# A change to a kernel

A Trainium2 kernel in Tile for eight cores. Each change is traced through the code before it is run; then its result is given, and at the end why.

## The reference

~~~python
import jax, jax.numpy as jnp
from jax import lax
import numpy as np
D_MODEL = 1024
BATCH = 1
SEQ = 512
DEPTH = 1
PLE_DIM = 256
CONV_WIDTH = 1024
CONV_K = 3
N_HEADS = 4
QK_DIM = 1024
V_DIM = 2048
DK = QK_DIM // N_HEADS
DV = V_DIM // N_HEADS
CHUNK = 64
EPS = 1e-6
SPLIT_SIZES = (CONV_WIDTH, CONV_WIDTH, CONV_WIDTH, CONV_WIDTH,
               QK_DIM, QK_DIM, V_DIM, V_DIM, V_DIM, N_HEADS, N_HEADS,
               D_MODEL, D_MODEL)
N_IN = sum(SPLIT_SIZES)
SPLIT_POINTS = tuple(int(s) for s in np.cumsum(SPLIT_SIZES)[:-1])
kernel_name = "hybrid_shortconv_mlstm_gated_merge"
def rmsnorm(x, g):
    xf = x.astype(jnp.float32)
    y = xf * lax.rsqrt(jnp.mean(xf * xf, axis=-1, keepdims=True) + EPS)
    return (y * g.astype(jnp.float32)).astype(x.dtype)
def causal_short_conv(u, w, b):
    s = u.shape[1]
    up = jnp.pad(u, ((0, 0), (CONV_K - 1, 0), (0, 0)))
    y = up[:, 0:s] * w[0]
    for j in range(1, CONV_K):
        y = y + up[:, j:j + s] * w[j]
    return y + b
def mlstm_chunkwise(q, k, v, i_raw, f_raw):
    bsz, s = q.shape[0], q.shape[1]
    nc = s // CHUNK
    f32 = jnp.float32
    def to_chunks(t):
        return t.astype(f32).reshape(bsz, nc, CHUNK, N_HEADS, -1).transpose(1, 0, 3, 2, 4)
    def gate_chunks(t):
        return t.astype(f32).reshape(bsz, nc, CHUNK, N_HEADS).transpose(1, 0, 3, 2)
    qc = to_chunks(q) * (DK ** -0.5)
    kc = to_chunks(k)
    vc = to_chunks(v)
    lic = gate_chunks(i_raw)
    lfc = jax.nn.log_sigmoid(gate_chunks(f_raw))
    mask = jnp.tril(jnp.ones((CHUNK, CHUNK), dtype=bool))
    def step(carry, xs):
        c_st, n_st, m_st = carry
        qq, kk, vv, li, lf = xs
        bcum = jnp.cumsum(lf, axis=-1)
        dmat = bcum[..., :, None] - bcum[..., None, :] + li[..., None, :]
        dmat = jnp.where(mask, dmat, -jnp.inf)
        a = bcum + m_st[..., None]
        m_row = jnp.maximum(a, jnp.max(dmat, axis=-1))
        sc = jnp.einsum('bhld,bhsd->bhls', qq, kk) * jnp.exp(dmat - m_row[..., None])
        inter = jnp.exp(a - m_row)
        num = (jnp.einsum('bhls,bhsv->bhlv', sc, vv)
               + inter[..., None] * jnp.einsum('bhld,bhdv->bhlv', qq, c_st))
        den = jnp.sum(sc, axis=-1) + inter * jnp.einsum('bhld,bhd->bhl', qq, n_st)
        h = num / jnp.maximum(jnp.abs(den), jnp.exp(-m_row))[..., None]
        b_last = bcum[..., -1]
        g = b_last[..., None] - bcum + li
        m_new = jnp.maximum(b_last + m_st, jnp.max(g, axis=-1))
        w = jnp.exp(g - m_new[..., None])
        decay = jnp.exp(b_last + m_st - m_new)
        c_new = decay[..., None, None] * c_st + jnp.einsum('bhsd,bhsv->bhdv', kk * w[..., None], vv)
        n_new = decay[..., None] * n_st + jnp.einsum('bhs,bhsd->bhd', w, kk)
        return (c_new, n_new, m_new), h
    init = (jnp.zeros((bsz, N_HEADS, DK, DV), f32),
            jnp.zeros((bsz, N_HEADS, DK), f32),
            jnp.full((bsz, N_HEADS), -jnp.inf, f32))
    _, hs = lax.scan(step, init, (qc, kc, vc, lic, lfc))
    return hs.transpose(1, 0, 3, 2, 4).reshape(bsz, s, N_HEADS, DV)
def setup_float32(seed: int = 0) -> dict:
    key = jax.random.key(0)
    ks = jax.random.split(key, 16)
    nrm = jax.random.normal
    f32 = jnp.float32
    x = nrm(ks[0], (BATCH, SEQ, D_MODEL), f32)
    p = nrm(ks[1], (DEPTH, BATCH, SEQ, PLE_DIM), f32)
    g_mix = 1.0 + 0.02 * nrm(ks[2], (DEPTH, D_MODEL), f32)
    w_in = nrm(ks[3], (DEPTH, D_MODEL, N_IN), f32) * D_MODEL ** -0.5
    conv_w = nrm(ks[4], (DEPTH, CONV_K, CONV_WIDTH), f32) * CONV_K ** -0.5
    conv_b = 0.02 * nrm(ks[5], (DEPTH, CONV_WIDTH), f32)
    w_a_out = nrm(ks[6], (DEPTH, CONV_WIDTH, D_MODEL), f32) * CONV_WIDTH ** -0.5
    gb_noise = 0.1 * nrm(ks[7], (DEPTH, 2 * N_HEADS), f32)
    f_offset = jnp.concatenate([jnp.zeros((N_HEADS,), f32), jnp.linspace(3.0, 6.0, N_HEADS, dtype=f32)])
    b_gates = gb_noise + f_offset
    g_head = 1.0 + 0.02 * nrm(ks[8], (DEPTH, V_DIM), f32)
    w_b_out = nrm(ks[9], (DEPTH, V_DIM, D_MODEL), f32) * V_DIM ** -0.5
    w_o = nrm(ks[10], (DEPTH, D_MODEL, D_MODEL), f32) * D_MODEL ** -0.5
    g_ple = 1.0 + 0.02 * nrm(ks[11], (DEPTH, D_MODEL), f32)
    w_ple_gate = nrm(ks[12], (DEPTH, D_MODEL, D_MODEL), f32) * D_MODEL ** -0.5
    w_ple = nrm(ks[13], (DEPTH, PLE_DIM, D_MODEL), f32) * PLE_DIM ** -0.5
    g_final = 1.0 + 0.02 * nrm(ks[14], (D_MODEL,), f32)
    return {"x": x, "p": p, "g_mix": g_mix, "w_in": w_in, "conv_w": conv_w,
            "conv_b": conv_b, "w_a_out": w_a_out, "b_gates": b_gates,
            "g_head": g_head, "w_b_out": w_b_out, "w_o": w_o, "g_ple": g_ple,
            "w_ple_gate": w_ple_gate, "w_ple": w_ple, "g_final": g_final}
def reference_float32(x, p, g_mix, w_in, conv_w, conv_b, w_a_out, b_gates, g_head,
              w_b_out, w_o, g_ple, w_ple_gate, w_ple, g_final):
    bsz, s = x.shape[0], x.shape[1]
    for l in range(DEPTH):
        hn = rmsnorm(x, g_mix[l])
        proj = jnp.einsum('bsd,de->bse', hn, w_in[l])
        (xa, ba, ca, za, q, k, v, o, zb, ig, fg, ga, gb) = jnp.split(proj, SPLIT_POINTS, axis=-1)
        ya = ba * causal_short_conv(ca * xa, conv_w[l], conv_b[l])
        ya = jnp.einsum('bsc,cd->bsd', ya * jax.nn.silu(za), w_a_out[l])
        ig = ig + b_gates[l, :N_HEADS]
        fg = fg + b_gates[l, N_HEADS:]
        hb = mlstm_chunkwise(q.reshape(bsz, s, N_HEADS, DK), k.reshape(bsz, s, N_HEADS, DK),
                             v.reshape(bsz, s, N_HEADS, DV), ig, fg)
        hb = rmsnorm(hb, g_head[l].reshape(N_HEADS, DV)).reshape(bsz, s, V_DIM).astype(x.dtype)
        yb = jax.nn.sigmoid(o) * hb * jax.nn.silu(zb)
        yb = jnp.einsum('bsv,vd->bsd', yb, w_b_out[l])
        merged = jax.nn.sigmoid(ga) * ya + jax.nn.sigmoid(gb) * yb
        x = x + jnp.einsum('bsd,de->bse', merged, w_o[l])
        gate = jax.nn.sigmoid(jnp.einsum('bsd,de->bse', rmsnorm(x, g_ple[l]), w_ple_gate[l]))
        x = x + gate * jnp.einsum('bsp,pd->bsd', p[l], w_ple[l])
    return rmsnorm(x, g_final)
_drawn_inputs = setup_float32
def setup_float32(seed=0):
    import zlib
    import numpy as np
    out = dict(_drawn_inputs(seed))
    spreads = {}
    factors = {'g_mix': 4.185,
     'conv_b': 44.696,
     'g_head': 64.0,
     'g_ple': 64.0,
     'g_final': 8.251,
     'p': 8.0,
     'w_ple_gate': 8.0,
     'w_ple': 8.0}
    for name, (base, spread) in spreads.items():
        noise = np.random.default_rng([zlib.crc32(name.encode()), seed]).standard_normal(out[name].shape)
        drawn = base * np.exp(spread * noise) if base else spread * noise
        out[name] = __import__('jax').numpy.asarray(drawn.astype(out[name].dtype))
    for name, factor in factors.items():
        out[name] = (out[name] * factor).astype(out[name].dtype)
    return out
def setup_inputs():
    return {k: jnp.asarray(v).astype(jnp.bfloat16) for k, v in setup_float32(0).items()}
def reference(**inputs):
    out = reference_float32(**{k: v.astype(jnp.float32) for k, v in inputs.items()})
    return jax.tree.map(lambda v: v.astype(jnp.bfloat16), out)
~~~

## The kernel

This version passes the check below.

~~~python
import math
from contextlib import ExitStack
import concourse.bass as bass
from concourse import mybir
from concourse.libnrt import PhysicalAddress, get_dma_mask_from_physical, logical_to_physical_core_id
F32 = mybir.dt.float32
F16 = mybir.dt.float16
BF16 = mybir.dt.bfloat16
ACT = mybir.ActivationFunctionType
OP = mybir.AluOpType
AX = mybir.AxisListType
ALL = ("core_a", "core_b", "hbm")
PAIRS = ("core_a", "core_b")
S, D, KB, TB, TL = 512, 1024, 8, 4, 64
EPS = 1e-6
NF = 12
NWARM = 11
OFF = dict(xa=0, ba=1024, ca=2048, za=3072, q=4096, k=5120, v=6144, o=8192, zb=10240,
           gates=12288, ga=12296, gb=13320)
def peer(arm, r):
    phys = logical_to_physical_core_id(arm.logical - arm.logical % 8 + r, arm.node_id_4, trn_type="TRN2")
    return PhysicalAddress.from_phys(phys), get_dma_mask_from_physical(int(arm) % 128, phys)
def send(cc, sem, arm, r, dst, src):
    pa, mask = peer(arm, r)
    cc.remote_dma(dst, src, remote_sem=sem, pid=pa.pnc, routing_id=pa.rid, dma_engine_mask=mask)
def input_shard_spec():
    return {
        "p": (None, None, ALL, None),
        "conv_w": (None, None, PAIRS),
        "conv_b": (None, PAIRS),
        "g_head": (None, ALL),
    }
def kernel(tc, ins, outs):
    nc = tc.nc
    pe, dve, act, pool, sp = nc.tensor, nc.vector, nc.scalar, nc.gpsimd, nc.sync
    ET = mybir.EngineType
    out = outs[0]
    win = ins["w_in"][0].rearrange("(k p) n -> p k n", p=128)
    ALLC = [list(range(8))]
    def after(later, earlier):
        tc.add_manual_dep(later.ins, earlier.ins.name,
                          mybir.DependencyInfo(mybir.DependencyClass.Sync, mybir.DependencyReason.DATA),
                          reason="load order")
    with ExitStack() as st:
        cp = st.enter_context(tc.sbuf_pool(name="const", bufs=1))
        wp = st.enter_context(tc.sbuf_pool(name="wts", bufs=1))
        bp = st.enter_context(tc.sbuf_pool(name="big", bufs=1))
        kp = st.enter_context(tc.sbuf_pool(name="work", bufs=2))
        pp = st.enter_context(tc.psum_pool(name="psum", bufs=8))
        st.enter_context(tc.manual_schedule(engines={ET.PE, ET.SP, ET.DVE, ET.Activation}))
        w1 = ExitStack()
        w1p = w1.enter_context(tc.sbuf_pool(name="w1", bufs=1))
        def psum(shape=(128, 512), dt=F32):
            return pp.tile(list(shape), dt, name="ps", tag="ps")
        def ft(nm, shape=(128, S)):
            return kp.tile(list(shape), F32, name=nm, tag="f", bufs=NF)
        u_snd = bp.tile([128, 8, 2, TL], BF16, name="u_snd")
        u_rcv = bp.tile([128, 8, 2, TL], BF16, name="u_rcv")
        ya_snd = bp.tile([128, 8, TL], BF16, name="ya_snd")
        ya_rcv = bp.tile([128, 8, TL], BF16, name="ya_rcv")
        sg_snd = bp.tile([128, 8, 2, TL], BF16, name="sg_snd")
        sg_rcv = bp.tile([128, 8, 2, TL], BF16, name="sg_rcv")
        st_snd = bp.tile([128, TB], F32, name="st_snd")
        st_rcv = bp.tile([128, 8, TB], F32, name="st_rcv")
        o_snd = bp.tile([TL, D], BF16, name="o_snd")
        yx = bp.tile([128, 2, S], BF16, name="yx")
        yx_rcv = bp.tile([128, S], BF16, name="yx_rcv")
        qk = bp.tile([128, 2, 2, S], F16, name="qk")
        cst = ExitStack()
        cc = cst.enter_context(tc.collective(replica_groups=ALLC, sems=6,
                                            shared_outs=[qk[:], yx_rcv[:], u_rcv[:], ya_rcv[:], sg_rcv[:], st_rcv[:]]))
        xt = w1p.tile([128, TB, D], BF16, name="xt")
        gmx = cp.tile([8, 128], BF16, name="gmx")
        for tb in range(TB):
            sp.dma_start(out=xt[:, tb, :], in_=ins["x"][0, tb * 128:(tb + 1) * 128, :])
            if tb == 0:
                sp.dma_start(out=gmx[:], in_=ins["g_mix"][0].rearrange("(a b) -> a b", b=128))
        act.preload_act_table_set("natural_log_exp_and_others")
        def index(eng):
            pid = eng.partition_id()
            return pid, (pid >> 1).with_bounds(min_val=0, max_val=3), (pid & 1).with_bounds(min_val=0, max_val=1)
        pid, hd, par = index(sp)
        _, _, par_act = index(act)
        loads = []
        def chain(ins_, depth):
            if len(loads) >= depth:
                after(ins_, loads[-depth])
            loads.append(ins_)
        wv = w1p.tile([128, KB, 264], BF16, name="wv")
        sp.dma_start(out=wv[:, :, 0:256], in_=win[:, :, bass.ds(OFF["v"] + pid * 256, 256)])
        sp.dma_start(out=wv[:, :, 256:264], in_=win[:, :, OFF["gates"]:OFF["gates"] + 8])
        bgb = cp.tile([128, 8], BF16, name="bgb")
        sp.dma_start(out=bgb[:], in_=ins["b_gates"][0:1, :].to_broadcast([128, 8]))
        def load_w(nm, off, n):
            w = w1p.tile([128, KB, n], BF16, name="w_" + nm)
            chain(sp.dma_start(out=w[:], in_=win[:, :, bass.ds(off, n)]), 4)
            return w
        wqk = load_w("qk", OFF["q"] + par * 1024 + hd * 256, 256)
        wo_ = load_w("o", OFF["o"] + pid * 256, 256)
        wzb = load_w("zb", OFF["zb"] + pid * 256, 256)
        vecs = cp.tile([128, 128], BF16, name="vecs")
        dve.memset(vecs[:], 0.0)
        sp.dma_start(out=vecs[0:8, :], in_=ins["g_ple"][0].rearrange("(a b) -> a b", b=128))
        sp.dma_start(out=vecs[8:14, :], in_=ins["conv_w"][0].rearrange("c (b p) -> (c b) p", p=128))
        sp.dma_start(out=vecs[14:16, :], in_=ins["conv_b"][0].rearrange("(b p) -> b p", p=128))
        sp.dma_start(out=vecs[16:18, :], in_=ins["g_head"][0].rearrange("(a b) -> a b", b=128))
        sp.dma_start(out=vecs[18:26, :], in_=ins["g_final"][:].rearrange("(a b) -> a b", b=128))
        GPLE, CW, GH, GF = 0, 8, 16, 18
        wc1 = load_w("c1", par * OFF["za"] + hd * 256, 256)
        wc2 = load_w("c2", ((pid + 1) & 1) * 1024 + (hd * 256 + 1024), 256)
        wgg = load_w("gg", OFF["ga"] + par * 1024 + hd * 256, 256)
        pown = cp.tile([TL, 256], BF16, name="pown")
        sp.dma_start(out=pown[:], in_=ins["p"][0, 0])
        wple = wp.tile([128, 2, D], BF16, name="wple")
        chain(sp.dma_start(out=wple[:], in_=ins["w_ple"][0].rearrange("(k p) n -> p k n", p=128)), 3)
        def load_full(nm, src, kb):
            w = wp.tile([128, kb, D], BF16, name="f_" + nm)
            v = src.rearrange("(k p) n -> p k n", p=128)
            for i in range(kb):
                chain(sp.dma_start(out=w[:, i, :], in_=v[:, i, :]), 4)
            return w
        wb = load_full("wb", ins["w_b_out"][0], 16)
        wa = load_full("wa", ins["w_a_out"][0], 8)
        wo = load_full("wo", ins["w_o"][0], 8)
        wg = load_full("wg", ins["w_ple_gate"][0], 8)
        warm = cp.tile([128, 512], BF16, name="warm")
        dve.memset(warm[:], 0.0)
        nhalf = cp.tile([128, 4], F32, name="nhalf")
        dve.memset(nhalf[:], -0.5)
        def ident(dt, nm):
            t = cp.tile([128, 128], dt, name=nm)
            dve.memset(t[:], 0.0)
            pool.affine_select(out=t[:], in_=t[:], compare_op=OP.not_equal, fill=1.0, base=0,
                               pattern=[[-1, 128]], channel_multiplier=1)
            return t
        idb = ident(BF16, "idb")
        id16 = ident(F16, "id16")
        id32 = ident(F32, "id32")
        mask = cp.tile([128, 128], F32, name="mask")
        dve.memset(mask[:], 0.0)
        pool.affine_select(out=mask[:], in_=mask[:], compare_op=OP.is_ge, fill=-1e30, base=0,
                           pattern=[[1, 128]], channel_multiplier=-1)
        tri = cp.tile([128, 128], F32, name="tri")
        dve.memset(tri[:], 1.0)
        pool.affine_select(out=tri[:], in_=tri[:], compare_op=OP.is_ge, fill=0.0, base=0,
                           pattern=[[1, 128]], channel_multiplier=-1)
        ones32 = cp.tile([128, 512], F32, name="ones32")
        dve.memset(ones32[:], 1.0)
        onesb = cp.tile([128, 128], BF16, name="onesb")
        dve.memset(onesb[:], 1.0)
        epsc = cp.tile([128, 1], F32, name="epsc")
        dve.memset(epsc[:], EPS)
        ups = [kp.tile([128, S + 2], F32, name="ups%d" % b, bufs=1) for b in range(2)]
        for b in range(2):
            dve.memset(ups[b][:, 0:2], 0.0)
        ctab = cp.tile([128, 2, 9], F32, name="ctab")
        dve.memset(ctab[:], 0.0)
        dve.memset(ctab[:, 1, 4:6], 0.5)
        dve.memset(ctab[:, 1, 8:9], 0.5)
        _, hd_dve, par_dve = index(dve)
        wps = psum()
        def warmup(n):
            for i in range(n):
                pe.matmul(wps[:], lhsT=warm[:, 0:128], rhs=warm[:], start=True, stop=True)
        warmup(8)
        gmp = psum((128, 8), BF16)
        pe.transpose(gmp[:], gmx[:], idb[0:8, 0:8])
        gmT = cp.tile([128, 8], F32, name="gmT")
        ss = kp.tile([128, TB], F32, name="ss", bufs=1)
        rr = kp.tile([128, TB], F32, name="rr", bufs=1)
        hT = bp.tile([128, KB, S], F16, name="hT")
        vsb = bp.tile([128, TB, 256], F16, name="vsb")
        gr = kp.tile([128, TB, 8], F32, name="gr", bufs=1)
        dgs = {}
        def sumsq(tb):
            junk = kp.tile([128, D], BF16, name="junk", tag="f", bufs=NF)
            act.activation(junk[:], xt[:, tb, :], ACT.Square, accum_out=ss[:, tb:tb + 1])
        def norm_r(tb):
            dve.tensor_scalar(rr[:, tb:tb + 1], ss[:, tb:tb + 1], 1.0 / D, EPS, op0=OP.mult, op1=OP.add)
            pool.tensor_tensor(rr[:, tb:tb + 1], rr[:, tb:tb + 1], nhalf[:, 0:1], op=OP.pow)
        def norm_d(tb):
            dgs[tb] = kp.tile([128, 128], F16, name="dg", bufs=4)
            dve.tensor_scalar(dgs[tb][:], id16[:], rr[:, tb:tb + 1], None, op0=OP.mult)
        def tr(tb, h):
            ps = psum((128, 4, 128))
            for k in range(4):
                kb = h * 4 + k
                pe.matmul(ps[:, k, :], lhsT=xt[:, tb, kb * 128:(kb + 1) * 128], rhs=dgs[tb][:],
                          start=True, stop=True)
            return ps
        def evac(tb, h, ps, eng):
            if eng is dve:
                dve.tensor_tensor(hT[:, h * 4:h * 4 + 4, tb * 128:(tb + 1) * 128], ps[:],
                                  gmT[:, h * 4:h * 4 + 4].unsqueeze(2).to_broadcast([128, 4, 128]), op=OP.mult)
            else:
                for k in range(4):
                    act.activation(hT[:, h * 4 + k, tb * 128:(tb + 1) * 128], ps[:, k, :], ACT.Copy,
                                   scale=gmT[:, h * 4 + k:h * 4 + k + 1])
        def vproj(tb):
            ps = psum((128, 264))
            for kb in range(KB):
                pe.matmul(ps[:], lhsT=hT[:, kb, tb * 128:(tb + 1) * 128], rhs=wv[:, kb, :],
                          start=kb == 0, stop=kb == KB - 1)
            return ps
        def vevac(tb, ps):
            dve.tensor_tensor(gr[:, tb, :], ps[:, 256:264], bgb[:], op=OP.add)
            act.copy(vsb[:, tb, :], ps[:, 0:256])
        for tb in range(TB):
            sumsq(tb)
        norm_r(0)
        dve.tensor_copy(gmT[:], gmp[:])
        norm_d(0)
        t00, t01 = tr(0, 0), tr(0, 1)
        for i in range(6):
            pe.matmul(wps[:, 0:256], lhsT=warm[:, 0:128], rhs=warm[:, 0:256], start=True, stop=True)
        norm_r(1)
        evac(0, 0, t00, dve)
        norm_d(1)
        t10, t11 = tr(1, 0), tr(1, 1)
        norm_r(2)
        evac(0, 1, t01, dve)
        evac(1, 1, t11, act)
        norm_d(2)
        v0 = vproj(0)
        t20, t21 = tr(2, 0), tr(2, 1)
        norm_r(3)
        evac(1, 0, t10, dve)
        norm_d(3)
        v1 = vproj(1)
        t30, t31 = tr(3, 0), tr(3, 1)
        evac(2, 0, t20, dve)
        evac(2, 1, t21, act)
        evac(3, 0, t30, dve)
        v2 = vproj(2)
        evac(3, 1, t31, dve)
        v3 = vproj(3)
        vevac(0, v0)
        vevac(1, v1)
        vevac(2, v2)
        vevac(3, v3)
        def proj(w, j=0, at=None, also=None):
            ps = psum()
            for kb in range(KB):
                if kb == at:
                    also()
                pe.matmul(ps[:], lhsT=w[:, kb, j * 128:(j + 1) * 128], rhs=hT[:, kb, :],
                          start=kb == 0, stop=kb == KB - 1)
            return ps
        il = kp.tile([128, 2, TB], F32, name="il", bufs=1)
        fr = kp.tile([128, TB], F32, name="fr", bufs=1)
        dve.tensor_copy(fr[:], gr[:, :, bass.ds(hd_dve + 4, 1)].squeeze(2))
        dve.tensor_copy(il[:, 0, :], gr[:, :, bass.ds(hd_dve, 1)].squeeze(2))
        fa = kp.tile([128, TB], F32, name="fa", bufs=1)
        act.activation(fa[:], fr[:], ACT.Abs)
        act.activation(fa[:], fa[:], ACT.Exp, scale=-1.0)
        act.activation(fa[:], fa[:], ACT.Ln, bias=1.0)
        dve.scalar_tensor_tensor(out=il[:, 1, :], in0=fr[:], scalar=0.0, in1=fa[:],
                                 op0=OP.min, op1=OP.subtract)
        lfb = kp.tile([128, TB], F32, name="lfb", bufs=1)
        dve.memset(lfb[:, 0:1], 0.0)
        dve.tensor_tensor_scan(lfb[:, 1:], ones32[:, 0:TB - 1], il[:, 1, 0:TB - 1], 0.0, op0=OP.mult, op1=OP.add)
        def gate_cols():
            pe.matmul(fps[:], lhsT=tri[:], rhs=il[:, 1, :], start=True, stop=False)
            pe.matmul(fps[:], lhsT=ones32[:, 0:128], rhs=lfb[:], start=False, stop=True)
        fps = psum((128, TB))
        def qkproj(j, **kw):
            act.copy(qk[:, bass.ds(par_act, 1), j, :].squeeze(1), proj(wqk, j, **kw)[:])
        qkproj(0, at=6, also=gate_cols)
        Fcol = kp.tile([128, TB], F32, name="Fcol", bufs=1)
        dve.tensor_copy(Fcol[:], fps[:])
        g = kp.tile([128, TB], F32, name="g", bufs=1)
        dve.tensor_tensor(g[:], il[:, 0, :], Fcol[:], op=OP.subtract)
        gc = kp.tile([128, TB], F32, name="gc", bufs=1)
        dve.tensor_scalar(gc[:], g[:], -math.log(16.0), None, op0=OP.add)
        gps = psum()
        def gate_rows():
            for tb in range(TB):
                pe.matmul(gps[:, tb * 128:(tb + 1) * 128], lhsT=g[:, tb:tb + 1].to_broadcast([128, 128]),
                          rhs=id32[:], start=True, stop=True)
        qkproj(1, at=1, also=gate_rows)
        M = ft("M")
        dve.tensor_tensor_scan(M[:], ones32[:], gps[:], -3.0e38, op0=OP.mult, op1=OP.max)
        nM = ft("nM", (128, TB, 128))
        dve.tensor_tensor(nM[:], mask[:].unsqueeze(1).to_broadcast([128, TB, 128]),
                          M[:].rearrange("p (a b) -> p a b", b=128), op=OP.subtract)
        for arm in tc.SwitchCoreId([ET.Pool], n=128):
            me = arm.logical % 8
            send(cc, cc.sems[4], arm, me ^ 1, qk[:, me & 1], qk[:, me & 1])
            cc.wait_inc(cc.sems[4], bin(peer(arm, me ^ 1)[1]).count("1"), acquire=[qk[:]])
        qT, kT = qk[:, 0], qk[:, 1]
        xown = bp.tile([128, D], BF16, name="xown")
        dve.tensor_copy(xown[:], xt[:, bass.ds(hd_dve, 1), :].squeeze(1))
        xsel = cp.tile([128, TL], BF16, name="xsel")
        dve.tensor_copy(xsel[:], idb[:, bass.ds(par_dve * TL, TL)])
        W = []
        for j in range(TB):
            w = ft("W%d" % j, (128, S - 128 * j))
            act.activation(w[:, 0:128], nM[:, j, :], ACT.Exp, bias=gc[:, j:j + 1])
            if j < TB - 1:
                act.activation(w[:, 128:], M[:, (j + 1) * 128:], ACT.Exp, bias=gc[:, j:j + 1], scale=-1.0)
            W.append(w)
        Mcol = kp.tile([128, TB], F32, name="Mcol", bufs=1)
        for j in range(TB):
            jk = kp.tile([128, 128], F32, name="jk")
            dve.scalar_tensor_tensor(out=jk[:], in0=M[:, j * 128:(j + 1) * 128], scalar=1.0, in1=id32[:],
                                     op0=OP.mult, op1=OP.mult, accum_out=Mcol[:, j:j + 1])
        dve.tensor_tensor(Mcol[:], Mcol[:], Fcol[:], op=OP.add)
        em = kp.tile([128, TB], F32, name="em", bufs=1)
        act.activation(em[:], Mcol[:], ACT.Exp, scale=-1.0)
        vps = psum((128, 128), BF16)
        pe.transpose(vps[:], vecs[:], idb[:])
        vec = cp.tile([128, 26], F32, name="vec")
        dve.tensor_copy(vec[:], vps[:, 0:26])
        dve.tensor_copy(ctab[:, 0, 0:8], vec[:, CW:CW + 8])
        csel = cp.tile([128, 9], F32, name="csel")
        dve.tensor_copy(csel[:], ctab[:, bass.ds(par_dve, 1), :].squeeze(1))
        gh4 = cp.tile([128, 2], F32, name="gh4")
        dve.tensor_scalar(gh4[:], vec[:, GH:GH + 2], 0.25, None, op0=OP.mult)
        to, tz, Bn = [None] * 2, [None] * 2, [None] * 2
        def gate_o(b):
            ps = proj(wo_, b)
            to[b] = ft("to")
            act.activation(to[b][:], ps[:], ACT.Tanh, scale=0.5)
        def gate_z(b, ps):
            tz[b] = ft("tz")
            act.activation(tz[b][:], ps[:], ACT.Tanh, scale=0.5)
        def gate_m(b, ps):
            dve.scalar_tensor_tensor(out=to[b][:], in0=to[b][:], scalar=1.0, in1=ps[:], op0=OP.add, op1=OP.mult)
            dve.scalar_tensor_tensor(out=tz[b][:], in0=tz[b][:], scalar=1.0, in1=to[b][:], op0=OP.add, op1=OP.mult)
        def gate_n(b):
            Bn[b] = ft("Bn")
            dve.scalar_tensor_tensor(out=Bn[b][:], in0=nps[b][:], scalar=gh4[:, b:b + 1], in1=tz[b][:],
                                     op0=OP.mult, op1=OP.mult)
        gate_o(0)
        pz = proj(wzb, 0)
        gate_z(0, pz)
        P = []
        for j in range(TB):
            n = S - 128 * j
            sps = psum((128, n))
            for d in range(2):
                pe.matmul(sps[:], lhsT=kT[:, d, j * 128:(j + 1) * 128], rhs=qT[:, d, j * 128:],
                          start=d == 0, stop=d == 1)
            pj = kp.tile([128, n], BF16, name="P%d" % j, bufs=1)
            dve.tensor_tensor(pj[:], sps[:], W[j][:], op=OP.mult)
            P.append(pj)
        gate_m(0, pz)
        gate_o(1)
        nps = [psum(), psum()]
        sqs = []
        for b in range(2):
            for j in range(TB):
                pe.matmul(nps[b][:, j * 128:], lhsT=vsb[:, j, b * 128:(b + 1) * 128], rhs=P[j][:],
                          start=j == 0, stop=j == TB - 1)
            sq = kp.tile([128, S], BF16, name="sq")
            act.activation(sq[:], nps[b][:], ACT.Square, scale=512.0 ** -0.5)
            sqs.append(sq)
        dps = psum((128, 2, TB))
        for tb in range(TB):
            for j in range(tb + 1):
                pe.matmul(dps[:, 0, tb:tb + 1], lhsT=P[j][:, (tb - j) * 128:(tb - j + 1) * 128], rhs=onesb[:, 0:1],
                          start=j == 0, stop=j == tb)
        da = kp.tile([128, TB], F32, name="da", bufs=1)
        act.activation(da[:], dps[:, 0, :], ACT.Abs)
        dve.tensor_tensor(da[:], da[:], em[:], op=OP.max)
        dm2 = kp.tile([128, TB], F32, name="dm2", bufs=1)
        dve.scalar_tensor_tensor(out=dm2[:], in0=da[:], scalar=0.5 * EPS, in1=da[:], op0=OP.mult, op1=OP.mult)
        gate_n(0)
        qps = psum((128, TB))
        def ssq():
            for tb in range(TB):
                for b in range(2):
                    pe.matmul(qps[:, tb:tb + 1], lhsT=sqs[b][:, tb * 128:(tb + 1) * 128], rhs=onesb[:, 0:1],
                              start=b == 0, stop=b == 1)
        pz = proj(wzb, 1, at=6, also=ssq)
        dve.tensor_tensor(st_snd[:], qps[:], dm2[:], op=OP.add)
        inc = cc.remote_dma_broadcast_einops(st_rcv[:], st_snd[:], remote_sem=cc.sems[0], repeat="R p c -> S p R c")
        cc.wait_inc(cc.sems[0], inc, acquire=[st_rcv[:]])
        gate_z(1, pz)
        gate_m(1, pz)
        gate_n(1)
        yc = [None] * 2
        def conv_a(b, ps):
            t = ft("ct")
            act.activation(t[:], ps[:], ACT.Tanh, scale=csel[:, 8:9])
            dve.scalar_tensor_tensor(out=t[:], in0=t[:], scalar=1.0, in1=ps[:], op0=OP.add, op1=OP.mult)
            return t
        def conv_u(b, t, ps):
            dve.tensor_tensor(ups[b][:, 2:], ps[:], t[:], op=OP.mult)
            yc[b] = ft("yc")
            act.activation(yc[b][:], ups[b][:, 0:S], ACT.Identity, scale=csel[:, b:b + 1], bias=csel[:, 6 + b:7 + b])
        def conv_y(b):
            dve.scalar_tensor_tensor(out=yc[b][:], in0=ups[b][:, 1:1 + S], scalar=csel[:, 2 + b:3 + b],
                                     in1=yc[b][:], op0=OP.mult, op1=OP.add)
            dve.scalar_tensor_tensor(out=yx[:, b, :], in0=ups[b][:, 2:2 + S], scalar=csel[:, 4 + b:5 + b],
                                     in1=yc[b][:], op0=OP.mult, op1=OP.add)
        ct = conv_a(0, proj(wc1, 0))
        ps = proj(wc2, 0)
        rh = kp.tile([128, TB], F32, name="rh", bufs=1)
        h2 = (hd_dve * 2).with_bounds(min_val=0, max_val=6)
        h3 = (hd_dve * 2 + 1).with_bounds(min_val=1, max_val=7)
        dve.tensor_tensor(rh[:], st_rcv[:, bass.ds(h2, 1), :].squeeze(1), st_rcv[:, bass.ds(h3, 1), :].squeeze(1),
                          op=OP.add)
        pool.tensor_tensor(rh[:], rh[:], nhalf[:], op=OP.pow)
        conv_u(0, ct, ps)
        d32 = [kp.tile([128, 128], F32, name="d32", bufs=4) for _ in range(TB)]
        for tb in range(TB):
            (dve if tb < 2 else pool).tensor_scalar(d32[tb][:], id32[:], rh[:, tb:tb + 1], None, op0=OP.mult)
        ps = proj(wc1, 1)
        conv_y(0)
        ct = conv_a(1, ps)
        rps = psum()
        for tb in range(TB):
            pe.matmul(rps[:, tb * 128:(tb + 1) * 128], lhsT=ones32[:, 0:128], rhs=d32[tb][:], start=True, stop=True)
        rhb = ft("rhb")
        act.copy(rhb[:], rps[:])
        for b in range(2):
            dve.tensor_tensor(u_snd[:, :, b, :], Bn[b][:].rearrange("p (s t) -> p s t", t=TL),
                              rhb[:].rearrange("p (s t) -> p s t", t=TL), op=OP.mult)
        inc = cc.remote_dma_broadcast_einops(u_rcv[:], u_snd[:], remote_sem=cc.sems[1],
                                             rearrange="R p S b t -> S p R b t")
        cc.wait_inc(cc.sems[1], inc, acquire=[u_rcv[:]])
        conv_u(1, ct, proj(wc2, 1))
        conv_y(1)
        for arm in tc.SwitchCoreId([ET.Pool], n=128):
            me = arm.logical % 8
            send(cc, cc.sems[5], arm, me ^ 1, yx_rcv[:], yx[:, (me & 1) ^ 1])
            cc.wait_inc(cc.sems[5], bin(peer(arm, me ^ 1)[1]).count("1"), acquire=[yx_rcv[:]])
        ptp = psum((128, 2, TL), BF16)
        for j in range(2):
            pe.transpose(ptp[:, j, :], pown[:, j * 128:(j + 1) * 128], idb[0:TL, 0:TL])
        pT = kp.tile([128, 2, TL], BF16, name="pT", bufs=1)
        dve.tensor_copy(pT[:], ptp[:])
        for j in range(2):
            ps = proj(wgg, j)
            tg = ft("tg")
            act.activation(tg[:], ps[:], ACT.Tanh, scale=0.5)
            dve.tensor_scalar(sg_snd[:, :, j, :], tg[:].rearrange("p (s t) -> p s t", t=TL), 0.5, 0.5,
                              op0=OP.mult, op1=OP.add)
        inc = cc.remote_dma_broadcast_einops(sg_rcv[:], sg_snd[:], remote_sem=cc.sems[3],
                                             rearrange="R p S j t -> S p R j t")
        cc.wait_inc(cc.sems[3], inc, acquire=[sg_rcv[:]])
        dve.tensor_tensor(ya_snd[:].rearrange("p s t -> p (s t)"), yx[:, bass.ds(par_dve, 1), :].squeeze(1),
                          yx_rcv[:], op=OP.mult)
        inc = cc.remote_dma_broadcast_einops(ya_rcv[:], ya_snd[:], remote_sem=cc.sems[2],
                                             rearrange="R p S t -> S p R t")
        cc.wait_inc(cc.sems[2], inc, acquire=[ya_rcv[:]])
        sgv = sg_rcv[:].rearrange("p (h g) j t -> p g h j t", g=2)
        dgf = cp.tile([128, KB, 128], BF16, name="dgf")
        for m in range(KB):
            dve.tensor_scalar(dgf[:, m, :], idb[:], vec[:, GF + m:GF + m + 1], None, op0=OP.mult)
        cst.close()
        w1.close()
        op_ = st.enter_context(tc.sbuf_pool(name="o", bufs=1, reuse_waits="tile"))
        o_rcv = op_.tile([TL, 8, D], BF16, name="o_rcv")
        c2 = st.enter_context(tc.collective(replica_groups=ALLC, sems=1, shared_outs=[o_rcv[:]]))
        H = 4
        def halves():
            return [psum((128, H, TL)) for _ in range(2)]
        x1p = halves()
        for m in range(KB):
            pe.matmul(x1p[m // H][:, m % H, :], lhsT=xown[:, m * 128:(m + 1) * 128], rhs=xsel[:],
                      start=m % H == 0, stop=False, skip_group_check=True)
        plp = psum((128, KB, TL))
        for m in range(KB):
            for j in range(2):
                pe.matmul(plp[:, m, :], lhsT=wple[:, j, m * 128:(m + 1) * 128], rhs=pT[:, j, :],
                          start=j == 0, stop=j == 1)
        plh = ft("plh", (128, KB, TL))
        act.activation(plh[:], plp[:], ACT.Copy, scale=0.5)
        act.preload_act_table_set("natural_log_exp_and_others")
        ybp = halves()
        for m in range(KB):
            for r in range(8):
                for b in range(2):
                    pe.matmul(ybp[m // H][:, m % H, :], lhsT=wb[:, r * 2 + b, m * 128:(m + 1) * 128],
                              rhs=u_rcv[:, r, b, :], start=r == 0 and b == 0, stop=r == 7 and b == 1)
        yap = halves()
        def mul_g(nm, src, gate, h):
            t = ft(nm, (128, H, TL))
            dve.tensor_tensor(t[:].rearrange("p (a j) t -> p a j t", j=2),
                              src[h][:].rearrange("p (a j) t -> p a j t", j=2),
                              sgv[:, gate, 2 * h:2 * h + 2], op=OP.mult)
            return t
        mg = [kp.tile([128, H, TL], BF16, name="mg%d" % h, bufs=1) for h in range(2)]
        m2 = [mul_g("m2%d" % h, ybp, 1, h) for h in range(2)]
        for m in range(KB):
            h = m // H
            for r in range(8):
                pe.matmul(yap[h][:, m % H, :], lhsT=wa[:, r, m * 128:(m + 1) * 128], rhs=ya_rcv[:, r, :],
                          start=r == 0, stop=r == 7)
            if m % H == H - 1:
                m1 = mul_g("m1%d" % h, yap, 0, h)
                dve.tensor_tensor(mg[h][:], m1[:], m2[h][:], op=OP.add)
        for h in range(2):
            for m in range(KB):
                for r in range(H):
                    pe.matmul(x1p[m // H][:, m % H, :], lhsT=wo[:, h * H + r, m * 128:(m + 1) * 128],
                              rhs=mg[h][:, r, :], start=False, stop=h == 1 and r == H - 1, skip_group_check=True)
        xg = [kp.tile([128, H, TL], BF16, name="xg%d" % h, bufs=1) for h in range(2)]
        sq1 = [kp.tile([128, H, TL], BF16, name="sq1%d" % h, bufs=1) for h in range(2)]
        xpl = [ft("xpl%d" % h, (128, H, TL)) for h in range(2)]
        zp = [psum((128, 2, TL)) for _ in range(4)]
        r1b = psum((128, TL))
        r1s = kp.tile([128, TL], F32, name="r1s", bufs=1)
        def scale_x(h):
            dve.tensor_tensor(xg[h][:], x1p[h][:], vec[:, GPLE + h * H:GPLE + (h + 1) * H].unsqueeze(2)
                              .to_broadcast([128, H, TL]), op=OP.mult)
        def sq_x(h):
            act.activation(sq1[h][:], x1p[h][:], ACT.Square)
        def zmm(m, h):
            for r in range(H):
                pe.matmul(zp[m // 2][:, m % 2, :], lhsT=wg[:, h * H + r, m * 128:(m + 1) * 128],
                          rhs=xg[h][:, r, :], start=h == 0 and m % 2 == 0 and r == 0,
                          stop=h == 1 and r == H - 1, skip_group_check=True)
        scale_x(0)
        sq_x(1)
        scale_x(1)
        sq_x(0)
        for m in range(4):
            zmm(m, 0)
        for m in range(KB):
            mm_ = (m + H) % KB
            pe.matmul(r1b[:], lhsT=onesb[:], rhs=sq1[mm_ // H][:, mm_ % H, :], start=m == 0, stop=m == KB - 1)
        act.activation(r1s[:], r1b[:], ACT.Ln, scale=1.0 / D, bias=epsc[:])
        act.activation(r1s[:], r1s[:], ACT.Exp, scale=-0.5)
        act.preload_act_table_set("exp_and_others")
        dve.tensor_tensor(xpl[0][:], x1p[0][:], plh[:, 0:H, :], op=OP.add)
        dve.tensor_tensor(xpl[1][:], x1p[1][:], plh[:, H:2 * H, :], op=OP.add)
        for m in range(4, 8):
            zmm(m, 0)
        for m in range(KB):
            zmm(m, 1)
        zr = [kp.tile([128, 2, TL], F32, name="zr", bufs=4) for _ in range(4)]
        x2s = [kp.tile([128, 2, TL], BF16, name="x2", bufs=4) for _ in range(4)]
        sq2s = [kp.tile([128, 2, TL], BF16, name="sq2", bufs=4) for _ in range(4)]
        def z_a(i):
            dve.tensor_tensor(zr[i][:], zp[i][:], r1s[:].unsqueeze(1).to_broadcast([128, 2, TL]), op=OP.mult)
            act.activation(zr[i][:], zr[i][:], ACT.Tanh, scale=0.5)
        def z_b(i):
            dve.tensor_tensor(zr[i][:], zr[i][:], plh[:, 2 * i:2 * i + 2, :], op=OP.mult)
            (pool if i < 2 else dve).tensor_tensor(x2s[i][:], zr[i][:], xpl[i // 2][:, (i % 2) * 2:(i % 2) * 2 + 2, :], op=OP.add)
        def z_c(i):
            act.activation(sq2s[i][:], x2s[i][:], ACT.Square)
        z_a(0)
        z_a(1)
        z_b(0)
        z_a(2)
        z_c(0)
        z_b(1)
        z_a(3)
        z_c(1)
        z_b(2)
        z_c(2)
        z_b(3)
        z_c(3)
        otp = [psum((TL, 512)) for _ in range(2)]
        r2c = psum((TL, 1))
        for i in range(4):
            for j in range(2):
                m = 2 * i + j
                pe.matmul(otp[m // 4][:, (m % 4) * 128:(m % 4 + 1) * 128], lhsT=x2s[i][:, j, :], rhs=dgf[:, m, :],
                          start=True, stop=True)
            for j in range(2):
                pe.matmul(r2c[:], lhsT=sq2s[i][:, j, :], rhs=onesb[:, 0:1], start=i == 0 and j == 0,
                          stop=i == 3 and j == 1)
        r2 = kp.tile([TL, 1], F32, name="r2", bufs=1)
        dve.tensor_scalar(r2[:], r2c[:], 1.0 / D, EPS, op0=OP.mult, op1=OP.add)
        pool.tensor_tensor(r2[:], r2[:], nhalf[0:TL, 0:1], op=OP.pow)
        dve.tensor_scalar(o_snd[:, 0:512], otp[0][:], r2[:], None, op0=OP.mult)
        act.activation(o_snd[:, 512:], otp[1][:], ACT.Copy, scale=r2[:])
        for arm in tc.SwitchCoreId([ET.Pool], n=128):
            me = arm.logical % 8
            send(c2, c2.sems[0], arm, 0, o_rcv[:, me], o_snd[:])
            if me == 0:
                n = 0
                for r in range(8):
                    n += bin(get_dma_mask_from_physical(
                        logical_to_physical_core_id(arm.logical + r, arm.node_id_4, trn_type="TRN2"),
                        int(arm) % 128)).count("1")
                c2.wait_inc(c2.sems[0], n, acquire=[o_rcv[:]])
        with tc.If(pid == 0):
            sp.dma_start(out=out[0].rearrange("(r p) f -> p r f", p=TL), in_=o_rcv[:])
~~~

## The check

Each version is built for the chip and then run in the instruction-level simulator with its race detector on. The run must end, and the outputs must be finite and agree with the reference within bounds. A version can fail by a data race, a semaphore race, a deadlock, NaN or inf, wrong values, a read of memory that it has not written, or a refusal by the build. The simulator fills memory that was never written with NaN and refuses most reads of bytes that still belong to an earlier tile. Tile gives a tile its slot at its first write; tiles of one tag take their slots in the order in which the code first writes them, while other ready work may be reordered; a deadlock over slots is found when the kernel is built.

## Change 1, to the kernel above

~~~diff
--- before.py
+++ after.py
@@ -81,14 +81,18 @@
             return pid, (pid >> 1).with_bounds(min_val=0, max_val=3), (pid & 1).with_bounds(min_val=0, max_val=1)
         pid, hd, par = index(sp)
         _, _, par_act = index(act)
+        wgt = wp.tile([128, KB, D], BF16, name="f_wg")
+        xT = wgt[:, 0:4, :].rearrange("p a (b t) -> p (a b) t", t=S)
         loads = []
         def chain(ins_, depth):
             if len(loads) >= depth:
                 after(ins_, loads[-depth])
             loads.append(ins_)
         wv = w1p.tile([128, KB, 264], BF16, name="wv")
-        sp.dma_start(out=wv[:, :, 0:256], in_=win[:, :, bass.ds(OFF["v"] + pid * 256, 256)])
+        voff = OFF["v"] + pid * 256
+        sp.dma_start(out=wv[:, 0:4, 0:256], in_=win[:, 0:4, bass.ds(voff, 256)])
         sp.dma_start(out=wv[:, :, 256:264], in_=win[:, :, OFF["gates"]:OFF["gates"] + 8])
+        sp.dma_start(out=wv[:, 4:8, 0:256], in_=win[:, 4:8, bass.ds(voff, 256)])
         bgb = cp.tile([128, 8], BF16, name="bgb")
         sp.dma_start(out=bgb[:], in_=ins["b_gates"][0:1, :].to_broadcast([128, 8]))
         def load_w(nm, off, n):
@@ -113,8 +117,9 @@
         sp.dma_start(out=pown[:], in_=ins["p"][0, 0])
         wple = wp.tile([128, 2, D], BF16, name="wple")
         chain(sp.dma_start(out=wple[:], in_=ins["w_ple"][0].rearrange("(k p) n -> p k n", p=128)), 3)
-        def load_full(nm, src, kb):
-            w = wp.tile([128, kb, D], BF16, name="f_" + nm)
+        def load_full(nm, src, kb, w=None):
+            if w is None:
+                w = wp.tile([128, kb, D], BF16, name="f_" + nm)
             v = src.rearrange("(k p) n -> p k n", p=128)
             for i in range(kb):
                 chain(sp.dma_start(out=w[:, i, :], in_=v[:, i, :]), 4)
@@ -122,7 +127,7 @@
         wb = load_full("wb", ins["w_b_out"][0], 16)
         wa = load_full("wa", ins["w_a_out"][0], 8)
         wo = load_full("wo", ins["w_o"][0], 8)
-        wg = load_full("wg", ins["w_ple_gate"][0], 8)
+        wg = load_full("wg", ins["w_ple_gate"][0], 8, wgt)
         warm = cp.tile([128, 512], BF16, name="warm")
         dve.memset(warm[:], 0.0)
         nhalf = cp.tile([128, 4], F32, name="nhalf")
@@ -146,6 +151,8 @@
                            pattern=[[1, 128]], channel_multiplier=-1)
         ones32 = cp.tile([128, 512], F32, name="ones32")
         dve.memset(ones32[:], 1.0)
+        ones16 = cp.tile([128, 128], F16, name="ones16")
+        dve.memset(ones16[:], 1.0)
         onesb = cp.tile([128, 128], BF16, name="onesb")
         dve.memset(onesb[:], 1.0)
         epsc = cp.tile([128, 1], F32, name="epsc")
@@ -162,13 +169,14 @@
         def warmup(n):
             for i in range(n):
                 pe.matmul(wps[:], lhsT=warm[:, 0:128], rhs=warm[:], start=True, stop=True)
-        warmup(8)
+        warmup(5)
         gmp = psum((128, 8), BF16)
         pe.transpose(gmp[:], gmx[:], idb[0:8, 0:8])
         gmT = cp.tile([128, 8], F32, name="gmT")
         ss = kp.tile([128, TB], F32, name="ss", bufs=1)
         rr = kp.tile([128, TB], F32, name="rr", bufs=1)
         hT = bp.tile([128, KB, S], F16, name="hT")
+        rb = kp.tile([128, S], F16, name="rb", bufs=1)
         vsb = bp.tile([128, TB, 256], F16, name="vsb")
         gr = kp.tile([128, TB, 8], F32, name="gr", bufs=1)
         dgs = {}
@@ -185,59 +193,77 @@
             ps = psum((128, 4, 128))
             for k in range(4):
                 kb = h * 4 + k
-                pe.matmul(ps[:, k, :], lhsT=xt[:, tb, kb * 128:(kb + 1) * 128], rhs=dgs[tb][:],
+                pe.matmul(ps[:, k, :], lhsT=xt[:, tb, kb * 128:(kb + 1) * 128], rhs=idb[:],
                           start=True, stop=True)
             return ps
         def evac(tb, h, ps, eng):
             if eng is dve:
-                dve.tensor_tensor(hT[:, h * 4:h * 4 + 4, tb * 128:(tb + 1) * 128], ps[:],
+                dve.tensor_tensor(xT[:, h * 4:h * 4 + 4, tb * 128:(tb + 1) * 128], ps[:],
                                   gmT[:, h * 4:h * 4 + 4].unsqueeze(2).to_broadcast([128, 4, 128]), op=OP.mult)
             else:
                 for k in range(4):
-                    act.activation(hT[:, h * 4 + k, tb * 128:(tb + 1) * 128], ps[:, k, :], ACT.Copy,
+                    act.activation(xT[:, h * 4 + k, tb * 128:(tb + 1) * 128], ps[:, k, :], ACT.Copy,
                                    scale=gmT[:, h * 4 + k:h * 4 + k + 1])
-        def vproj(tb):
-            ps = psum((128, 264))
-            for kb in range(KB):
-                pe.matmul(ps[:], lhsT=hT[:, kb, tb * 128:(tb + 1) * 128], rhs=wv[:, kb, :],
+        def vproj(tb, ps, k0, k1):
+            for kb in range(k0, k1):
+                pe.matmul(ps[:], lhsT=xT[:, kb, tb * 128:(tb + 1) * 128], rhs=wv[:, kb, :],
                           start=kb == 0, stop=kb == KB - 1)
-            return ps
+        def gevac(tb, ps):
+            dve.scalar_tensor_tensor(out=gr[:, tb, :], in0=ps[:, 256:264], scalar=rr[:, tb:tb + 1], in1=bgb[:],
+                                     op0=OP.mult, op1=OP.add)
         def vevac(tb, ps):
-            dve.tensor_tensor(gr[:, tb, :], ps[:, 256:264], bgb[:], op=OP.add)
-            act.copy(vsb[:, tb, :], ps[:, 0:256])
+            act.activation(vsb[:, tb, :], ps[:, 0:256], ACT.Copy, scale=rr[:, tb:tb + 1])
+        def rrow(tb):
+            pe.matmul(rbp[:, tb * 128:(tb + 1) * 128], lhsT=ones16[:], rhs=dgs[tb][:], start=True, stop=True)
+        def scale_h(kb):
+            dve.tensor_tensor(hT[:, kb, :], xT[:, kb, :], rb[:], op=OP.mult)
         for tb in range(TB):
             sumsq(tb)
+        dve.tensor_copy(gmT[:], gmp[:])
+        t0 = tr(0, 0), tr(0, 1)
+        evac(0, 0, t0[0], dve)
+        evac(0, 1, t0[1], dve)
+        pe.matmul(wps[:, 0:256], lhsT=warm[:, 0:128], rhs=warm[:, 0:256], start=True, stop=True)
+        t1 = tr(1, 0), tr(1, 1)
         norm_r(0)
-        dve.tensor_copy(gmT[:], gmp[:])
-        norm_d(0)
-        t00, t01 = tr(0, 0), tr(0, 1)
-        for i in range(6):
-            pe.matmul(wps[:, 0:256], lhsT=warm[:, 0:128], rhs=warm[:, 0:256], start=True, stop=True)
+        evac(1, 0, t1[0], dve)
+        evac(1, 1, t1[1], dve)
+        t2 = tr(2, 0), tr(2, 1)
         norm_r(1)
-        evac(0, 0, t00, dve)
-        norm_d(1)
-        t10, t11 = tr(1, 0), tr(1, 1)
+        evac(2, 0, t2[0], dve)
+        t3 = tr(3, 0), tr(3, 1)
         norm_r(2)
-        evac(0, 1, t01, dve)
-        evac(1, 1, t11, act)
-        norm_d(2)
-        v0 = vproj(0)
-        t20, t21 = tr(2, 0), tr(2, 1)
+        evac(2, 1, t2[1], dve)
+        evac(3, 1, t3[1], act)
+        v = [psum((128, 264)) for _ in range(TB)]
+        rbp = psum()
+        vproj(0, v[0], 0, 4)
+        vproj(1, v[1], 0, 4)
         norm_r(3)
-        evac(1, 0, t10, dve)
-        norm_d(3)
-        v1 = vproj(1)
-        t30, t31 = tr(3, 0), tr(3, 1)
-        evac(2, 0, t20, dve)
-        evac(2, 1, t21, act)
-        evac(3, 0, t30, dve)
-        v2 = vproj(2)
-        evac(3, 1, t31, dve)
-        v3 = vproj(3)
-        vevac(0, v0)
-        vevac(1, v1)
-        vevac(2, v2)
-        vevac(3, v3)
+        evac(3, 0, t3[0], dve)
+        for tb in range(TB):
+            norm_d(tb)
+        vproj(0, v[0], 4, 8)
+        vproj(1, v[1], 4, 8)
+        for tb in range(TB):
+            rrow(tb)
+        act.copy(rb[:], rbp[:])
+        vproj(2, v[2], 0, 8)
+        gevac(0, v[0])
+        vevac(0, v[0])
+        gevac(1, v[1])
+        vevac(1, v[1])
+        vproj(3, v[3], 0, 8)
+        for kb in range(4):
+            scale_h(kb)
+        gevac(2, v[2])
+        vevac(2, v[2])
+        for kb in range(4, 6):
+            scale_h(kb)
+        gevac(3, v[3])
+        vevac(3, v[3])
+        for kb in range(6, 8):
+            scale_h(kb)
         def proj(w, j=0, at=None, also=None):
             ps = psum()
             for kb in range(KB):
~~~

### Trace

1. Hunks in order.
 - Hunk 1 adds `wgt` (pool `wp`, 16384 bytes per partition, name "f_wg") and a view `xT` over `wgt[:, 0:4, :]`. It also splits the `wv` load into k halves 0:4 and 4:8.
 - Hunk 2 gives `load_full` an optional target `w`.
 - Hunk 3 makes the `wg` load write into `wgt`, at its old place in the code.
 - Hunk 4 adds `ones16` (F16, 256 bytes). Hunk 5 cuts `warmup` to 5 and adds `rb` (F16, 1024 bytes).
 - Hunk 6 transposes with `idb`, evacuates to `xT`, splits `vproj` by k, and applies `rr` later in `gevac`, `vevac` and `scale_h`. It also adds `rbp` and reorders PE, DVE and ACT. PSUM tag "ps" (8 slots) is touched.

2. Shape of the view. `wgt` is [128, 8, 1024]; `wgt[:, 0:4, :]` has a=4, and `"p a (b t) -> p (a b) t", t=S` gives b=2, t=512. The a step is 1024 and the b step is 512, so they merge to one dim of 8 with step 512. `xT` is [128, 8, 512] BF16, covering elements 0 to 4095 of each partition, which is exactly `wgt[:, 0]` through `wgt[:, 3]`. The indexing is legal.

3. `wv` split. The columns 0:256 come in two DMAs over k 0:4 and 4:8, and columns 256:264 in one. Every byte of [8, 264] is written before `vproj`. `voff` is the former expression.

4. Space. In bytes per partition, with small tiles rounded to 32: `const` 9280 with `ones16`; `wts` 4096 + 32768 + 3 × 16384 = 86016; `big` 31904; `work` 46752 with `rb`; `w1` 8192 + 4224 + 24576 = 36992. The total is 210944 against about 208 KiB. It fits by about 1,900 bytes, and pool "o" (16384) comes only after `w1.close()`.

5. PSUM slots, in first-write order: wps 1, gmp 2, t0 3 and 4, t1 5 and 6, t2 7 and 8. t3 needs two more. wps ends with the matmul between t0 and t1; gmp ends with `dve.tensor_copy(gmT[:], gmp[:])`, which precedes every evac on DVE. So t3 takes those two.
 Then `v[0]` and `v[1]` take t0's slots after `evac(0, ...)`, `rbp` and `v[2]` take t1's, and `v[3]` one of t2's. The first writes run v0, v1, rbp, v2, v3, although the `psum()` calls run v0 to v3, rbp; slots follow the writes. Each release is a DVE evac earlier than any DVE wait on these new tiles, so no cycle appears.

6. Cross-engine order. DVE reaches `norm_d(tb)` after `evac(3, 0, ...)`. PE's `rrow` needs `dgs`, ACT's `act.copy(rb[:], rbp[:])` needs `rrow`, and DVE's `gevac(0)` needs PE's `vproj(0, v[0], 4, 8)`, which is issued before `rrow`. `scale_h` needs `rb`. ACT runs `evac(3, 1)` before the copy, and that needs t3 and `gmT`, not `rrow`. The order is acyclic.

7. Accumulation. `vproj(0, v[0], 0, 4)` starts at kb 0 and stays open while `v[1]` runs in another bank; kb 7 stops it. In `rbp`, four column blocks each have `start=True`. By the Trainium skill's PSUM page a start clears the bank's bits and not its data; each block is complete already, so all four survive.

8. Operands. `ones16` and `dgs` are both F16. ones.T @ diag(rr) puts rr of the token in every partition. `rr[:, tb:tb + 1]` is a [128, 1] F32 scalar for DVE and a scale for ACT; tokens lie on partitions in `v`, so the row scale is right. `scale_h` has both inputs in SBUF from partition 0. `xT` in BF16 rounds x·g more coarsely than F16 did, about 0.1% rms, similar to other BF16 stages here.

9. Lifetime of `wgt`: who writes its first four blocks last before `zmm`? The question is whether the `w_ple_gate` load comes after the last reader of `xT`.
 In the code, `wg = load_full("wg", ins["w_ple_gate"][0], 8, wgt)` stands right after the `wo` load and before `warm`. With kb=8 it issues, for i=0, `sp.dma_start(out=w[:, 0, :], ...)`; for i=3, `w[:, 3, :]`; for i=7, `w[:, 7, :]`. All of this precedes, in program order, every `evac`.

10. Dependencies are recorded in the order in which the code traces accesses. The first evac, `dve.tensor_tensor(xT[:, 0:4, 0:128], ...)`, writes k blocks 0 to 3, tokens 0 to 127. These bytes lie in `wgt[:, 0]` and `wgt[:, 1]`, already written by the DMAs of i=0 and i=1. That is a write after a write, so the evac waits for the weight loads and then overwrites them. The last ones, `evac(3, 1)` on ACT and `evac(3, 0)` on DVE, finish the job. After them all 4096 elements hold x·g and none of `w_ple_gate`'s rows 0 to 511 remains.

11. Could that wait hang? The SP loads wait on earlier loads by `chain` and on the early `dve.memset(vecs[:], 0.0)`, which precedes the evacs on DVE. None waits on an evac, so the loads finish and the evacs go on; they are merely late. The order is also enforced, so no race arises.

12. Is there a second load of `wg`? No later line of the kernel writes `wgt`; `load_full` is called four times, all in the load section. `SP` issues nothing else until the final output DMA.

13. The reader: `zmm(m, h)` uses `lhsT=wg[:, h * H + r, m * 128:(m + 1) * 128]`. For h=0, r=0 to 3 it reads blocks 0 to 3, now `xT`; for h=1 it reads blocks 4 to 7, which are intact. So for m=0, half of the contraction multiplies `xg[0]` by normalised-input data (size about 4) in place of weights (size about 8/32 = 0.25). The wrong half dominates `zp`.

14. Consequence. `zp` times `r1s` goes through `ACT.Tanh`, so it stays finite. The gate becomes a mostly saturated sign unrelated to the reference. It multiplies `plh`, whose scale is large because `p` and `w_ple` are each scaled by 8. `x2s` and the output then differ on a large share of the elements. Nothing reads unwritten bytes: the bytes belong to the same tile and were written.

15. Weighing. Steps 2 to 8 and 11 close without a fault; the precision change in step 8 is minor. Steps 9 to 14 hold on every schedule, because the tracked order itself puts the evac after the load. The forecast is that the build succeeds, the run ends without NaN, and the comparison fails through the gate computed from overwritten `w_ple_gate` rows.

Verdict before the run: it gives wrong values (chance of passing: 3 in 100).

### Result

The version gave wrong values.

~~~text
AssertionError: relative error 2.827162e-01 > 2e-2
assert 0.28271622820800435 < 0.02
~~~

## Trying a fix

Steps 9 to 13 found this fault: the evacs overwrite `w_ple_gate` in `wgt`, and `zmm` reads `xT` there. The relative error 2.827162e-01 against 2e-2 is the finite wrong output of step 14. The `wg` load must follow the last reader of `xT`, `scale_h(7)`.

~~~diff
--- before.py
+++ after.py
@@ -128,5 +128,4 @@
         wa = load_full("wa", ins["w_a_out"][0], 8)
         wo = load_full("wo", ins["w_o"][0], 8)
-        wg = load_full("wg", ins["w_ple_gate"][0], 8, wgt)
         warm = cp.tile([128, 512], BF16, name="warm")
         dve.memset(warm[:], 0.0)
@@ -265,4 +264,5 @@
         for kb in range(6, 8):
             scale_h(kb)
+        wg = load_full("wg", ins["w_ple_gate"][0], 8, wgt)
         def proj(w, j=0, at=None, also=None):
             ps = psum()
~~~

The loads now wait for `vproj` and `scale_h`, and `zmm` waits for the loads, so all eight blocks hold weights when read. SP has no earlier-needed work behind them, and no reader of `xT` needs `wg`, so no cycle appears. The space total is unchanged. The remaining risk is rounding: BF16 `xT` feeds products of several projections and a steep gate. The bound of 2e-2 probably leaves room for it. Chance of passing: 90 in 100.

The patched version passed the check.

The run confirms that with the `wg` load behind `scale_h` the comparison passes; the patched version was not run on a chip. The patch cures the fault and keeps the borrowed tile. It gives up the early load of `w_ple_gate`: blocks 4 to 7 never overlap `xT`, yet their DMAs stand behind it too, so they have more order than the bytes need. No other place shows the slip.

## Why change 1 failed

The deciding rule is that tracked dependencies follow the order in which the code issues the accesses, so of two writes to the same bytes of one tile the later one in the code is what a later reader finds. The kernel's code shows that order, and Tile enforces it. Before the change `wg` had a tile of its own and the evacs wrote `hT`. A chip running the failing version with that order enforced would compute the same wrong gate.

The trace in hindsight. Steps 9, 10 and 13 decided it. Steps 9 and 10 hold, and so does what step 13 says of the blocks read. Step 13 misnames the scratch: `xT` holds x·g before `rr` is applied, as step 10 says, so it is not normalised input. Step 12 is right that no second load exists, but its sentence that no later line writes `wgt` is false: the evacs write it through `xT`. The space total of step 4 rests on item sizes not itemised there; that the version built and ran to a comparison settles that it fits. The result also settles that the reordered PSUM slots and engine order cause no deadlock. The patched version differs only in the place of the load, so the BF16 rounding of `xT` in step 8 stays within the bound, and the split accumulation in step 7 is sound in the simulator.

To carry over. When a change borrows part of a weight tile as scratch before the weights are read, find the line that loads the borrowed part and check that it stands after the scratch's last reader in program order, since tracked dependencies enforce the written order even when it is the wrong one.
